# A change to a kernel

A Trainium2 kernel in raw Bass. Each change is traced through the code before it is run; then its result is given, and at the end why.

## The inputs

From the reference program:

~~~python
D_MODEL = 1024
BATCH = 1
SEQ = 512
DEPTH = 2
CHUNK = 64
N_EVEN = (DEPTH + 1) // 2
N_ODD = DEPTH // 2
EPS = 1e-6
POOL_WIDTH = D_MODEL // 2
POOL_WINDOWS = (2, 4, 8, 16)
POOL_N_GROUPS = len(POOL_WINDOWS)
POOL_GROUP = POOL_WIDTH // POOL_N_GROUPS
ATT_HEAD_DIM = 64
ATT_HEADS = (D_MODEL // 2) // ATT_HEAD_DIM
ATT_WIDTH = ATT_HEADS * ATT_HEAD_DIM
ATT_PREV_CHUNKS = 8
REL_CLIP = 256
MIX_IN = POOL_WIDTH + 3 * ATT_WIDTH
MIX_OUT = POOL_WIDTH + ATT_WIDTH
SSM_EXPAND = 2
SSM_D_INNER = SSM_EXPAND * D_MODEL
SSM_HEAD_DIM = 64
SSM_HEADS = SSM_D_INNER // SSM_HEAD_DIM
SSM_GROUPS = 8
SSM_HEADS_PER_GROUP = SSM_HEADS // SSM_GROUPS
SSM_D_STATE = 128
SSM_D_CONV = 4
SSM_CONV_DIM = SSM_D_INNER + 2 * SSM_GROUPS * SSM_D_STATE
SSM_IN = SSM_D_INNER + SSM_CONV_DIM + SSM_HEADS
DT_MIN = 0.001
DT_MAX = 0.1
MOE_GROUPS = 4
MOE_EXPERTS_PER_GROUP = 8
MOE_EXPERTS = MOE_GROUPS * MOE_EXPERTS_PER_GROUP
MOE_TOP_K = 2
MOE_D_FF = D_MODEL // 8
CTX_LEN = 256
GRID_W = 64
def setup_inputs(seed=0):
    out = dict(first_inputs(seed))
    for name, value in second_inputs(seed + 1).items():
        if name != "x":
            out[name + "_2"] = value
    return out
def setup_inputs(seed=0):
    import zlib
    import numpy as np
    out = dict(_drawn_inputs(seed))
    spreads = {}
    factors = {'rel_bias': 3.024,
     'ssm_conv_b': 3.513,
     'moe_b_group': 4.255,
     'moe_b_expert': 4.02,
     'cf_conv_b_2': 8.0,
     'cf_ln_b_2': 8.0,
     'att_sink_2': 8.0}
    for name, (base, spread) in spreads.items():
        noise = np.random.default_rng([zlib.crc32(name.encode()), seed]).standard_normal(out[name].shape)
        drawn = base * np.exp(spread * noise) if base else spread * noise
        out[name] = jnp.asarray(drawn.astype(out[name].dtype))
    for name, factor in factors.items():
        out[name] = (out[name] * factor).astype(out[name].dtype)
    return out
~~~

## The kernel

This version passes the check below. Parts that the changes do not touch are left out, as marked.

~~~python
from contextlib import ExitStack, contextmanager
import concourse.bass as bass
from concourse import mybir
F32 = mybir.dt.float32
ALU = mybir.AluOpType
ACT = mybir.ActivationFunctionType
AX = mybir.AxisListType.X
P = 128
S = 512
L = 256
D = 1024
KD = D // P
EPS = 1e-6
RING = 8
# ... lines 15 to 58 left out
class Count:
    def __init__(self, eng, key, sems, old, new):
        self.eng, self.key, self.sems, self.old, self.new = eng, key, sems, old, new
        self.n, self.local = {}, {}
        self.loop_name, self.i, self.last = None, None, None
    def landing(self, key, name):
        return self._bump(key, 16, name)
    def step(self, name=None):
        return self._bump(self.key, 1, name)
# ... lines 68 to 70 left out
        at = (key, self.loop_name, book[key])
# ... lines 72 to 77 left out
    def _value(self, at, lag=0):
# ... lines 79 to 85 left out
    def at(self, name, lag=0):
        return self._value(self.old[name], lag) if self.old else 1
    def own(self):
        return self._value(self.last)
    def doer(self, name):
        return self.sems(self.old[name][0] if self.old else self.key)
# ... lines 92 to 94 left out
        self.local, self.last = {}, None
# ... lines 96 to 102 left out
        self.last = (self.key, None, self.n.get(self.key, 0)) if self.n.get(self.key) else None
class Ring:
    def __init__(self, lane):
        self.lane, self.n, self.l, self.parts, self.cut = lane, 0, 0, [], None
    def next(self):
        if self.lane.loop_name is None:
            n = self.n
            self.n += 1
            if self.cut is None:
                return n % RING, ("use", n), self._flat(n - RING), 0
            slot = (n - self.cut) % RING2
            back = n - RING2 if n - RING2 >= self.cut else self.cut - 1 - (self.cut - 1 - slot) % RING
            return slot, ("use", n), self._flat(back), 0
        loop, l = self.lane.loop_name, self.l
        self.l += 1
        per = self.lane.old.get(("ring", loop), RING)
        back, lag = (l - RING, 0) if l >= RING else (l - RING + per, 1)
        return (self.n + l) % RING, ("use", loop, l), ("use", loop, back), lag
    def _flat(self, n):
        for start, per, count, loop in self.parts:
            if start <= n < start + per * count:
                return ("use", loop, (n - start) % per)
        return ("use", n) if n >= 0 else None
# ... lines 126 to 129 left out
    def leave(self, loop, count):
        self.lane.new[("ring", loop)] = self.l
# ... lines 132 to 134 left out
def program(nc, a, out, upto, old, new):
    ctx = ExitStack()
    with ctx:
# ... lines 138 to 147 left out
        ring = sb("ring", [P, RING, KD, P])
# ... lines 149 to 157 left out
        w_sum = ring[:, RING2:RING, :, :].rearrange("p a k n -> p (a k) n")
        AW = 29344
        arena = sb("arena", [P, AW])
# ... lines 161 to 173 left out
        tensor_done, scalar_done, vector_done, gpsimd_done = (
            sems("tensor_done"), sems("scalar_done"), sems("vector_done"), sems("gpsimd_done"))
# ... lines 176 to 188 left out
        weights_landed = [sems(f"weights_{i}") for i in range(RING)]
# ... lines 190 to 203 left out
        for _n, _w in (("zero", 1), ("one", 1), ("warm", 1), ("eps", 1), ("eps2", 1), ("mod", 96), ("mod2", 96), ("A", 8), ("A2", 8),
# ... lines 205 to 225 left out
        def bank(name):
            return psum[:, old.get(("bank", name), 0), :]
# ... lines 228 to 300 left out
        held.append([ring[:, i].rearrange("p k n -> p (k n)") for i in (RING2, RING2 + 1)]
# ... lines 302 to 304 left out
        spare_tiles = [ring[:, 0:3].rearrange("p a k n -> p (a k n)"), ring[:, 3:6].rearrange("p a k n -> p (a k n)"),
# ... lines 306 to 309 left out
        CTX_FIRST = [("att_k", 0), ("att_v", 0), ("att_q", 0)]
        CTX_LAST = [("att_q", 1), ("att_q", 2), ("att_q", 3), ("cf_g", 0), ("cf_a", 0)]
# ... lines 312 to 378 left out
        pT_context = w_sum.rearrange("p m n -> p (m n)")[:, 2 * S:4 * S].rearrange("p (a b) -> p a b", b=S)
# ... lines 380 to 421 left out
        COL = dict(ret_q=0, ret_k=512, ret_v=1024, ret_z=1536, sc_b=2048, sc_c=2560, sc_x=3072, sc_z=3584, cf_a=4096,
                   cf_g=4608, cf_z=5120, att_q=5632, att_k=6144, att_v=6272, att_z=6400, gates=6912)
        KEYS = (("att_k", 0), ("att_v", 0))
        def first_pairs(l):
            cf = lambda c: (("cf_g", l, c), ("cf_a", l, c))
            q = lambda c: (("att_q", l, c), ("att_q", l, c + 1))
            return [cf(0), q(0), cf(1), q(2), cf(2), cf(3)]
# ... lines 429 to 441 left out
        def pairs(l):
            return first_pairs(l) + late_pairs(l)
        def after(a):
            some = first_pairs(a[1]) if a[0] in ("cf_g", "att_q") else late_pairs(a[1])
# ... lines 446 to 452 left out
        def before_sums(a):
            order = [p[0] for l in range(2) for p in pairs(l) if (p[0][0] == "by") == (a[0] == "by")]
            i = order.index(a)
            return order[i - 1] if i else None
        def depth(a):
            return 2 if a[0] == "by" else 4
        def sum_tile(a):
            return by_sum if a[0] == "by" else w_sum
        def blocks(a):
            if a[0] == "att_q" or a[0] in ("cf_g", "cf_a") and not ctx_here(*a):
# ... lines 463 to 468 left out
        def cu_parts(l, c, h):
            row = cu[c][:, 15:15 + S].rearrange("p (b h n) -> p h b n", h=2, n=P)[:, h]
            return [(row, 0, 2)] + ([(cu[c][:, 15 + CO + P * h:15 + CO + P * h + P].unsqueeze(1), 2, 3)] if ctx_here("cf_g", l, c) else [])
        def half4(t, h):
            return t.rearrange("p k n -> p (k n)").rearrange("p (j h n) -> p h j n", h=2, n=P)[:, h]
        def pair_dst(a):
            n, l, c = a[0], a[1], a[2]
            return {"ret_q": (rq, ("rq", l, c)), "ret_k": (rk, ("rk", l, c)), "ret_v": (rv, ("rv", l, c)),
                    "sc_c": (sc_in[:, 0, :], ("sc_cc", l, c)), "sc_x": (sc_in[:, 1, :], ("sc_xx", l, c)),
                    "sc_b": (sc_in[:, 0, :], ("sc_bb", l, c)), "att_q": (q_[:, c % 4, :], ("q_raw", l, c))}.get(n, (None, None))
# ... lines 479 to 494 left out
        def jobname(*x):
            return ("job",) + x
# ... lines 497 to 522 left out
        def _(eng):
            pe = Count(eng, "tensor_done", sems, old, new)
# ... lines 525 to 527 left out
            def job(*name):
                name = jobname(*name)
                if pe.loop_name is None:
# ... lines 531 to 537 left out
                    if b in held:
                        eng.wait_ge(pe.doer(("free",) + held[b]), pe.at(("free",) + held[b]))
                else:
# ... lines 541 to 543 left out
                    if b in st["in"]:
                        eng.wait_ge(pe.doer(("free",) + st["in"][b]), pe.at(("free",) + st["in"][b]))
                    else:
                        last = old.get(("lastjobs", pe.loop_name), {})
                        if b in last:
                            eng.wait_ge(pe.doer(("free",) + last[b]), pe.at(("free",) + last[b], lag=1))
# ... lines 550 to 553 left out
            def take(name=None):
                slot, use, _, _ = slots.next()
                if name is not None:
                    new[("slot", name)] = slot
                    new[("use", name)] = use
                eng.wait_ge(weights_landed[slot], pe.at(("landed",) + use))
                return ring[:, slot], ("freed",) + use
# ... lines 561 to 574 left out
            def pair(a, b, src, ready=None, between=None):
                nb = blocks(a)
                wa, used_a = take(a)
                wb, used_b = take(b)
# ... lines 579 to 585 left out
                low = lambda h: lambda k: flat(T3_first[:, k, :], nb) if h and a[0] in ("cf_g", "att_q") else halved(src[:, k, :], h, nb)
                high = lambda h: lambda k: halved(src[:, kd_ + k, :], h, nb)
                total = lambda j: lambda k: flat(T_[:, j, k, :], nb)
                s = lambda j: sum_tile(a)[:, kd_ * j:kd_ * j + kd_, :]
                x, x_full = job(*b, "0")
                if ready == "m":
                    for c in range(4):
                        eng.wait_ge(vector_done, pe.at(("mrg", a[1], c)))
# ... lines 594 to 600 stand in the diff
                        eng.wait_ge(vector_done, pe.at(("mrg", a[1], c)))
                w, w_full = job(*a, "0")
                product(w, wa[:, kd_:2 * kd_, :], high(0), True, ("P2", a))
# ... lines 604 to 626 stand in the diff
                    eng.wait_ge(vector_done, pe.at(("T4", ready, a[1])))
                product(x, wb[:, kd_:2 * kd_, :], total(2), False, [x_full, used_a, used_b])
            quads = {}
            def quad_part(q, kp):
                if kp == 0:
                    quads[q] = job("quad", q)
# ... lines 633 to 650 left out
            def norm_sum(name, src_n=KD, c=False, x=True):
# ... lines 652 to 661 left out
                for k in range(src_n):
# ... lines 663 to 672 left out
                    last = [("sq_used", name, k)]
                    if k == src_n - 1:
                        last.append(bc[1] if c else bx[1])
                    mm.then_inc(tensor_done, pe.step(last))
# ... lines 677 to 846 left out
            two = {}
# ... lines 848 to 855 left out
            def pair_head(g, n):
                a_, b_ = pair_jobs(g, n)
                wa, wb = take(("wa", g, n)), take(("wb", g, n))
                x = job(*b_[1:])
                half_product(x[0], wa[0][:, 0:4, :], low(0), True, ("Q1", g, n))
                w = job(*a_[1:])
                half_product(w[0], wa[0][:, 4:8, :], high(0), True, ("Q2", g, n))
                two[g, n] = wa, wb, x
            def pair_middle(g, n, beside=None):
                sums, st_ = pair_sum_tile(g, n), "A" if g == "A" else "ssm"
                wa, wb, x = two[g, n]
                z = job("ssm_z", g, n)
                eng.wait_ge(gpsimd_done, pe.at(("S1", "ssm", g, n)))
# ... lines 869 to 871 left out
                eng.wait_ge(gpsimd_done, pe.at(("S2", "ssm", g, n)))
                eng.wait_ge(vector_done, pe.at(("T2", st_)))
                half_product(x[0], sums[:, 4:8, :], total(g, 1), False, ("Q6", g, n))
                eng.wait_ge(scalar_done, pe.at(("copy_3", "ssm", g, n)))
                eng.wait_ge(gpsimd_done, pe.at(("S4", "ssm", g, n)))
                half_product(z[0], sums[:, 8:12, :], high(1), False, ("Q3", g, n))
                eng.wait_ge(scalar_done, pe.at(("copy_2", "ssm", g, n)))
                eng.wait_ge(gpsimd_done, pe.at(("S3", "ssm", g, n)))
                eng.wait_ge(vector_done, pe.at(("T3", st_)))
                half_product(x[0], wb[0][:, 0:4, :], low(1), False, ("Q7", g, n))
                if beside:
                    beside()
            def pair_tail(g, n):
                wa, wb, x = two[g, n]
                eng.wait_ge(vector_done, pe.at(("C22", "ssm", g, n)))
                eng.wait_ge(vector_done, pe.at(("T4", "A" if g == "A" else "ssm")))
                half_product(x[0], wb[0][:, 4:8, :], total(g, 2), False, [x[1], wa[1], wb[1]])
# ... lines 889 to 921 left out
            def scoresA(h):
                po, c = 64 * (h % 2), h // 2
                eng.wait_ge(scalar_done, pe.at(("qkA", c)))
                eng.wait_ge(scalar_done, pe.at(("qkA", 4 + c)))
                for t in range(4):
                    b, full = job("scA", h, t)
                    n = P * (t + 1)
                    nc.tensor.matmul(b[:, 0:n], qk[po:po + 64, c, t * P:(t + 1) * P],
                                            qk[po:po + 64, 4 + c, 0:n], start=True, stop=True).then_inc(tensor_done, pe.step(full))
# ... lines 931 to 936 left out
            for h in range(8):
# ... lines 938 to 950 left out
                po = 64 * (h % 2)
                for t in range(4):
                    mm = nc.tensor.matmul(b[po:po + 64, t * P:S], vTok[:, t, 64 * h:64 * h + 64],
# ... lines 954 to 1074 left out
            if stage_on(6):
                eng.wait_ge(small_landed, pe.at("small"))
                for l in range(2 if upto > 6 else 1):
# ... lines 1078 to 1105 left out
                    for n, q in KEYS:
                        linear((n, l, q), h_, c=l == 1, ready=("b2", l) if n == "att_k" else None)
# ... lines 1108 to 1110 left out
                    for i, (one, two) in enumerate(first_pairs(l)):
# ... lines 1112 to 1204 left out
                    def ret_kv(h):
                        eng.wait_ge(scalar_done, pe.at(("rk_tok", l, h)))
                        eng.wait_ge(gpsimd_done, pe.at(("rv_w", l, h)))
# ... lines 1208 to 1216 left out
                    def ret_out(h):
                        eng.wait_ge(scalar_done, pe.at(("rv_tok", l, h)))
                        eng.wait_ge(vector_done, pe.at(("rsc", l, h)))
                        eng.wait_ge(gpsimd_done, pe.at(("rq_w", l, h)))
# ... lines 1221 to 1289 left out
        def _(eng):
            sp = Count(eng, "sync_none", sems, old, new)
            slots = Ring(sp)
            outstanding = {}
            def put(src, dst=None):
                slot, use, before, lag = slots.next()
# ... lines 1296 to 1298 left out
                eng.dma_start(to, src).then_inc(weights_landed[slot], sp.landing(f"weights_{slot}", ("landed",) + use))
# ... lines 1300 to 1316 left out
            def expert_put(l, *some):
                for e in some:
# ... lines 1319 to 1322 left out
                            eng.wait_ge(tensor_done, sp.at(("full",) + (jobname("ssm", 7, "z1", "x") if l else jobname("cT", KD - 1))))
                    elif e == 2:
                        eng.wait_ge(tensor_done, sp.at(("full",) + jobname("out" + "AM"[l], 0, "x")))
                    elif e == 4:
                        eng.wait_ge(tensor_done, sp.at(("full",) + jobname("quad", QUAD_MOE[l])))
                    elif e == 5:
                        eng.wait_ge(tensor_done, sp.at(("full",) + jobname("h_tok", l, 3, 1)))
# ... lines 1330 to 1334 left out
                    elif e % HELD == 4:
                        eng.dma_start(ring[:, RING2:RING2 + 2].rearrange("p s k n -> p (s k n)"), w[:, 0:2 * D]).then_inc(expert_landed[4], sp.landing("expert_4", None))
# ... lines 1337 to 1417 left out
        def _(eng):
            ac = Count(eng, "scalar_done", sems, old, new)
# ... lines 1420 to 1429 left out
            def evac(job_, out_, n=S, rows=None, name=None):
                j = jobname(*job_)
                eng.wait_ge(ac.doer(("full",) + j), ac.at(("full",) + j))
# ... lines 1433 to 1437 left out
                eng.wait_ge(tensor_done, ac.at(("full",) + j))
                act(out_, bank(j)[:, 0:n], ACT.Tanh, scale=0.5).then_inc(scalar_done, ac.step(name))
            def squares(name, src, wait, n=KD, ctxs=None, first=0):
                for k in range(first, first + n):
                    wait(k)
                    prev = sq_state["hist"]
                    if len(prev) >= 2:
                        eng.wait_ge(ac.doer(("sq_used",) + prev[-2]), ac.at(("sq_used",) + prev[-2]))
                    if n == 1 and prev:
                        eng.wait_ge(ac.doer(("sq_used",) + prev[-1]), ac.at(("sq_used",) + prev[-1]))
# ... lines 1448 to 1452 left out
            def squares_of(kind, l, first):
                squares(("b2", 1) if kind == "b2" else "fin2", lambda k: xT[:, k, :],
                        lambda k: eng.wait_ge(vector_done, ac.at(("x_new", l + 1, k))), n=2, first=first,
# ... lines 1456 to 1465 left out
                    eng.wait_ge(tensor_done, ac.at(("full",) + j))
# ... lines 1467 to 1497 left out
                    eng.wait_ge(tensor_done, ac.at(("full",) + jobname("turn", QUAD_ORDER[QUAD_ORDER.index(q) - 1])))
# ... lines 1499 to 1534 left out
                eng.wait_ge(tensor_done, ac.at(("full",) + j))
# ... lines 1536 to 1546 left out
            for h in range(8):
                for t in range(4):
                    j = jobname("ptA", h, t)
                    eng.wait_ge(tensor_done, ac.at(("full",) + j))
                    if h >= 1:
                        eng.wait_ge(tensor_done, ac.at(("full",) + jobname("oA", h - 1)))
# ... lines 1553 to 1556 left out
                po = 64 * (h % 2)
                evac(("oA", h), aT[po:po + 64, 4 + h // 2, :], rows=(po, po + 64), name=("oA_c", h))
# ... lines 1559 to 1581 left out
                        eng.wait_ge(tensor_done, ac.at(("full",) + j))
# ... lines 1583 to 1601 left out
            if stage_on(3):
# ... lines 1603 to 1611 left out
                act(dtT[0:32, 1, :], dtT[0:32, 1, :], ACT.Ln, bias=col("one", rows=32)).then_inc(scalar_done, ac.step("dt_ln"))
# ... lines 1613 to 1627 left out
                def z_gate(g, zz):
# ... lines 1629 to 1631 left out
                    eng.wait_ge(ac.doer(("full",) + j), ac.at(("full",) + j))
# ... lines 1633 to 1648 left out
                        eng.wait_ge(tensor_done, ac.at(("full",) + j))
# ... lines 1650 to 1686 left out
                eng.wait_ge(tensor_done, ac.at(("full",) + j))
# ... lines 1688 to 1699 left out
                eng.wait_ge(tensor_done, ac.at(("full",) + j))
                act(rstd[:, 0:S], bank(j), ACT.Ln, bias=col("eps2"), scale=1.0 / D).then_inc(scalar_done, ac.step(("free",) + j))
                j = jobname("ss", "fin1", "x")
                eng.wait_ge(tensor_done, ac.at(("full",) + j))
# ... lines 1704 to 1707 left out
            if stage_on(6):
# ... lines 1709 to 1714 left out
                act(col("lgt", 0, 16), col("lgt", 0, 16), ACT.Ln, bias=col("one")).then_inc(scalar_done, ac.step("lgt"))
                zn = {"n": 0}
                def z_tanh_halves(z, order):
# ... lines 1718 to 1721 left out
                    for tag in order:
                        j = jobname(*z, tag)
                        eng.wait_ge(ac.doer(("full",) + j), ac.at(("full",) + j))
                        act(halved(zt(n), int(tag), nb), flat(bank(j), nb), ACT.Tanh, scale=0.5).then_inc(scalar_done, ac.step(("zt", n, tag)))
                def copies(a, b, beside=None):
                    w = blocks(a) * P
                    last = before(a)
                    x, z = bank(jobname(*b, "0")), bank(jobname(*a, "1"))
                    eng.wait_ge(tensor_done, ac.at(("P1", a)))
                    if last:
                        eng.wait_ge(vector_done, ac.at(("C22", last)))
# ... lines 1733 to 1735 left out
                    eng.wait_ge(tensor_done, ac.at(("P6", a)))
                    if last:
                        eng.wait_ge(vector_done, ac.at(("C12", last)))
                    copy(part_sum[:, 1, 0:w], x[:, 0:w]).then_inc(scalar_done, ac.step(("copy_2", a)))
                    eng.wait_ge(tensor_done, ac.at(("P5", a)))
# ... lines 1741 to 1746 left out
                    eng.wait_ge(tensor_done, ac.at(("full",) + j))
                    copy(halved(dst, 0, nb), flat(bank(j), nb)).then_inc(scalar_done, ac.step([("free",) + j, name + ("0",)]))
                for l in range(2 if upto > 6 else 1):
# ... lines 1750 to 1755 left out
                    for (n, q), to, name in zip(KEYS, (k_raw, v_raw), ("k_raw", "v_raw")):
# ... lines 1757 to 1762 left out
                    def cf_tanh(c):
                        eng.wait_ge(vector_done, ac.at(("cu_free", l, c)))
                        for h in range(2):
                            j = jobname("cf_g", l, c, "01"[h])
                            eng.wait_ge(ac.doer(("full",) + j), ac.at(("full",) + j))
# ... lines 1768 to 1777 left out
                    if cx:
                        eng.wait_ge(vector_done, ac.at(("cu_free", 0, 0)))
                        j = jobname("cf_g", 0, 0, "c")
                        eng.wait_ge(tensor_done, ac.at(("full",) + j))
                        act(cu[0][:, 15 + CO:15 + CO + L], bank(j)[:, 0:L], ACT.Tanh, scale=0.5).then_inc(scalar_done, ac.step([("free",) + j, ("cf_t", 0, 0, "c")]))
                    for i, (one, two) in enumerate(first_pairs(l)):
                        copies(one, two, beside=v_tok_out if i == 0 else None)
                        if one[0] == "cf_g":
                            cf_tanh(one[2])
                        else:
                            evac_half(two)
# ... lines 1789 to 1803 left out
                            eng.wait_ge(tensor_done, ac.at(("full",) + j))
# ... lines 1805 to 1811 left out
                        eng.wait_ge(tensor_done, ac.at(("full",) + jn))
# ... lines 1813 to 1822 left out
                            eng.wait_ge(tensor_done, ac.at(("full",) + jobname("av", l, rounds[r - 2][0])))
# ... lines 1824 to 1827 left out
                            eng.wait_ge(tensor_done, ac.at(("full",) + jn))
# ... lines 1829 to 1845 left out
                    def ret_decay(h):
# ... lines 1847 to 1850 left out
                        else:
                            eng.wait_ge(gpsimd_done, ac.at(("rq_w", l, h - 1)))
# ... lines 1853 to 1895 left out
                    for k in range(4):
                        eng.wait_ge(vector_done, ac.at(("cf_nd", l, k)))
                        if k == 0:
                            for pn, pk in sq_state["hist"]:
                                eng.wait_ge(ac.doer(("sq_used", pn, pk)), ac.at(("sq_used", pn, pk)))
# ... lines 1901 to 1919 left out
                    def gate_tanh(m, c, i, order):
# ... lines 1921 to 1925 left out
                        for tag in order:
                            j = jobname("gate", l, c, i, tag)
                            eng.wait_ge(ac.doer(("full",) + j), ac.at(("full",) + j))
# ... lines 1929 to 1949 left out
        def _(eng):
            ve = Count(eng, "vector_done", sems, old, new)
# ... lines 1952 to 1962 left out
            def full(*name):
                j = jobname(*name)
                eng.wait_ge(ve.doer(("full",) + j), ve.at(("full",) + j))
                return bank(j), ("free",) + j
            def landed(name):
                slot = old.get(("slot", name), 0)
                eng.wait_ge(weights_landed[slot], ve.at(("landed",) + old.get(("use", name), ("use", 0))))
                return ring[:, slot]
            def w_sums(a, b):
                wa, wb = landed(a), landed(b)
                last = before_sums(a)
                kd_, to = depth(a), sum_tile(a)
                if last:
                    eng.wait_ge(tensor_done, ve.at(("P5", last)))
                    eng.wait_ge(tensor_done, ve.at(("P6", last)))
                tt(to[:, 0:kd_, :], wb[:, 0:kd_, :], wb[:, kd_:2 * kd_, :], ALU.add).then_inc(vector_done, ve.step(("S1", a)))
                eng.wait_ge(vector_done, ve.own())
                tt(to[:, kd_:2 * kd_, :], to[:, 0:kd_, :], wa[:, 0:kd_, :], ALU.subtract).then_inc(vector_done, ve.step(("S2", a)))
                tt(wb[:, 0:kd_, :], wa[:, 0:kd_, :], wb[:, 0:kd_, :], ALU.subtract).then_inc(vector_done, ve.step(("S3", a)))
            def w_sum_4(a, b):
                slot = old.get(("slot", a), 0)
                last = before_sums(a)
                kd_, to = depth(a), sum_tile(a)
                if last:
                    eng.wait_ge(tensor_done, ve.at(("P3", last)))
                eng.wait_ge(vector_done, ve.at(("S2", a)))
                tt(to[:, 2 * kd_:3 * kd_, :], ring[:, slot, kd_:2 * kd_, :], to[:, kd_:2 * kd_, :], ALU.subtract).then_inc(vector_done, ve.step(("S4", a)))
            def combine(a, b, mid=None, late=None):
                nb = blocks(a)
                w = nb * P
                nxt = after(a)
                dst, name = pair_dst(a)
                ja0, ja1, jb0, jb1 = jobname(*a, "0"), jobname(*a, "1"), jobname(*b, "0"), jobname(*b, "1")
                eng.wait_ge(tensor_done, ve.at(("P2", a)))
                eng.wait_ge(scalar_done, ve.at(("copy_1", a)))
                if a[0] == "ret_q" and a[2]:
                    eng.wait_ge(gpsimd_done, ve.at(("rq_w", a[1], a[2] - 1)))
                to = flat(bank(ja0), nb) if dst is None else halved(dst, 0, nb)
                tt(to, flat(bank(ja0), nb), flat(part_sum[:, 0, :], nb), ALU.add).then_inc(vector_done, ve.step(
# ... lines 2002 to 2008 stand in the diff
                dst_b, name_b = pair_dst(b)
                to = flat(bank(jb1), nb) if dst_b is None else halved(dst_b, 1, nb)
                tt(to, flat(bank(jb0), nb), flat(part_sum[:, 0, :], nb), ALU.add).then_inc(vector_done, ve.step(
                    [("C22", a), ("full",) + jb1 if dst_b is None else name_b + ("1",)]))
                if late:
                    late()
                eng.wait_ge(tensor_done, ve.at(("P3", a)))
# ... lines 2016 to 2022 stand in the diff
                back = lambda x: x.rearrange("p (j r) -> p r j", r=4)
                if q < 6:
                    tt(back(col("mod", 16 * q, 16)), b[:, 0:16].rearrange("p (r j) -> p r j", j=4),
                       back(V("ada_b", 16 * q, 16)), ALU.add).then_inc(vector_done, ve.step([free, ("quad", q)]))
                    return
                bv = b[:, 0:32].rearrange("p (r v j) -> p r v j", v=2, j=4)
# ... lines 2029 to 2059 left out
            v.memset(col("one"), 1.0).then_inc(vector_done, ve.step())
# ... lines 2061 to 2071 left out
            eng.wait_ge(tensor_done, ve.at(("full",) + jobname("xT", KD - 1)))
# ... lines 2073 to 2078 left out
            def half_sums(to, st_):
                tt(to[:, 0], half(0, 1), half(0, 0), ALU.subtract).then_inc(vector_done, ve.step(("T1", st_)))
                eng.wait_ge(vector_done, ve.own())
                tt(to[:, 1], half(4, 1), to[:, 0], ALU.subtract).then_inc(vector_done, ve.step(("T2", st_)))
                eng.wait_ge(vector_done, ve.own())
                tt(to[:, 2], half(4, 0), to[:, 1], ALU.subtract).then_inc(vector_done, ve.step(("T4", st_)))
            def half_sum_3(st_):
                tt(half(0, 1), half(4, 1), half(0, 1), ALU.subtract).then_inc(vector_done, ve.step(("T3", st_)))
# ... lines 2087 to 2105 left out
            eng.wait_ge(tensor_done, ve.at(("full",) + jobname("inA", 1, "x")))
# ... lines 2107 to 2109 left out
            def pooling(g):
# ... lines 2111 to 2126 left out
                tt(other[:, 0:16], other[:, 16:32], src[:, 16:32], ALU.subtract).then_inc(vector_done, ve.step())
                stt(other[:, 32:16 + S], cur[:, 32:16 + S], 1.0 / WIN[g], src[:, 32:16 + S], ALU.mult, ALU.subtract).then_inc(vector_done, ve.step())
# ... lines 2129 to 2149 left out
                        eng.wait_ge(tensor_done, ve.at(("full",) + jobname("ptA", h - 2, t)))
# ... lines 2151 to 2188 left out
            def route(l):
# ... lines 2190 to 2200 left out
                tt(r1[:, :, 0:4], G, bc(m, 4), ALU.subtract).then_inc(vector_done, ve.step())
# ... lines 2202 to 2235 left out
                tt(rs_[:, 4, :], rs_[:, 3, :], rs_[:, 2, :], ALU.subtract).then_inc(vector_done, ve.step(("top2", l)))
# ... lines 2237 to 2258 left out
                tt(e_col[0:32, 3:4], e_col[0:32, 2:3], e_col[0:32, 1:2], ALU.subtract).then_inc(vector_done, ve.step())
# ... lines 2260 to 2277 left out
                tt(in_one[:, :, :], passed[:, :, 0:STEPS], passed[:, :, 1:STEPS + 1], ALU.subtract).then_inc(vector_done, ve.step())
# ... lines 2279 to 2357 left out
            if stage_on(3):
# ... lines 2359 to 2377 left out
                            eng.wait_ge(tensor_done, ve.at(("full",) + jobname("cb", g - 1, 3)))
# ... lines 2379 to 2412 left out
                def arg(h, t):
# ... lines 2414 to 2417 left out
                    ts(g_seg[:, h % 4, SOFF[t]:SOFF[t] + S - t * P], acs_b[:, h % 2, t * P:S],
                       dtTok[:, t, 32 + h:33 + h], 0.0, ALU.subtract, ALU.min).then_inc(vector_done, ve.step(("arg", h)))
# ... lines 2420 to 2468 left out
                        eng.wait_ge(tensor_done, ve.at(("full",) + jobname("ssm", 0, "z1", "x")))
# ... lines 2470 to 2558 left out
            if stage_on(6):
# ... lines 2560 to 2562 left out
                stt(col("lg", 0, 16), col("small", 0, 16), 0.0, col("lgt", 0, 16), ALU.min, ALU.subtract).then_inc(vector_done, ve.step())
# ... lines 2564 to 2581 left out
                for l in range(2 if upto > 6 else 1):
# ... lines 2583 to 2585 left out
                    if l:
                        modulated(("b2", l), V("norm_w_2", 8 * l, 8), M2(1, 0, 8), lambda k: M2(0, k), lambda k: xT[:, k, :],
                                  ctx_part=(M2(1, 0, 8, 1), lambda k: M2(0, k, 1, 1)))
                    lo0, lo1 = half4(hT[:, 0:4, :], 0), half4(hT[:, 0:4, :], 1)
                    hi0, hi1 = half4(hT[:, 4:8, :], 0), half4(hT[:, 4:8, :], 1)
                    rows_of = lambda j: T_sum[:, j].rearrange("p k (b n) -> p (k b) n", n=P)
                    eng.wait_ge(vector_done, ve.own())
# ... lines 2593 to 2602 stand in the diff
                            v.memset(cu[c][:, o:o + 15], 0.0).then_inc(vector_done, ve.step([("cu_free", l, c)]))
                    if cx:
                        x_between()
                    cw = lambda k, c: V(f"cf_conv_w_2{'ab'[l]}", 4 * k + c)
                    def glu(c):
                        for h in (1, 0):
                            eng.wait_ge(scalar_done, ve.at(("cf_t", l, c, "01"[h])))
# ... lines 2610 to 2629 left out
                    eng.wait_ge(ve.doer(("sq_used", ("b2", l), KD - 1)), ve.at(("sq_used", ("b2", l), KD - 1)))
# ... lines 2631 to 2642 left out
                    first = first_pairs(l)
# ... lines 2644 to 2648 left out
                    combine(*first[0], late=rotate_k)
                    glu(0)
                    taps(3)
                    combine(*first[1], mid=lambda: taps(3))
                    taps(4 if cx else 7)
                    combine(*first[2], mid=lambda: taps(6 if cx else 3), late=lambda: (rotate_q(0), rotate_q(1)))
                    glu(1)
                    taps(3 if cx else 1)
                    combine(*first[3], mid=lambda: taps(3))
                    taps(4 if cx else 7)
                    combine(*first[4], mid=lambda: taps(6 if cx else 3), late=lambda: (rotate_q(2), rotate_q(3)))
                    glu(2)
                    taps(3 if cx else 1)
                    combine(*first[5], mid=lambda: taps(6 if cx else 5), late=lambda: taps(3))
                    glu(3)
                    rounds = [(n, j) for n in x_tiles(l) for j in range(2)]
                    def att_max(r, n, j):
# ... lines 2666 to 2670 left out
                            eng.wait_ge(tensor_done, ve.at(("full",) + jobname("pt2", l, *rounds[r - 3], 4)))
# ... lines 2672 to 2689 left out
                        tt(col("stat", 16 * q + 12, 4), sink, col("stat", 16 * q, 4), ALU.subtract).then_inc(vector_done, ve.step(("nm2", l, n, j)))
# ... lines 2691 to 2706 left out
                    for r, (n, j) in enumerate(rounds):
# ... lines 2708 to 2719 left out
                        if r + 2 == len(rounds):
                            w_sums(*todo[0])
                            eng.wait_ge(tensor_done, ve.at(("full",) + jobname("pt2", l, n, j, 4)))
                            tt(rows_of(0), lo1, lo0, ALU.subtract).then_inc(vector_done, ve.step(("T1", "h", l)))
                            eng.wait_ge(vector_done, ve.own())
                            tt(rows_of(1), hi1, rows_of(0), ALU.subtract).then_inc(vector_done, ve.step(("T2", "h", l)))
                    zn["n"] += 4
                    eng.wait_ge(tensor_done, ve.at(("full",) + jobname("att_z", l, *z_parts(l, len(rounds) - 2)[0])))
                    tt(lo1, hi1, lo1, ALU.subtract).then_inc(vector_done, ve.step(("T3", "h", l)))
                    eng.wait_ge(vector_done, ve.own())
                    tt(rows_of(2), hi0, rows_of(1), ALU.subtract).then_inc(vector_done, ve.step(("T4", "h", l)))
                    eng.wait_ge(tensor_done, ve.at(("full",) + jobname("av", l, rounds[-1][0])))
                    w_sum_4(*todo[0])
# ... lines 2733 to 2801 left out
                    def ret_center(h):
                        for tag, o, w in parts(cx):
                            b, free = full("rm", l, h, tag)
                            stt(rnd[:, o:o + w], b[:, 0:w], 1.0 / P, ro[:, o:o + w], ALU.mult, ALU.subtract).then_inc(vector_done, ve.step([free, ("rnd", l, h, tag)]))
# ... lines 2806 to 2837 left out
                    def cf_center():
                        banks = [(o, w) + full("lm", l, tag) for tag, o, w in parts(cx, CO)]
                        for k in range(4):
                            for o, w, b, free in banks:
                                t_ = br[:, 8 + k, o:o + w]
                                stt(t_, b[:, 0:w], 1.0 / (4 * P), t_, ALU.mult, ALU.subtract).then_inc(vector_done, ve.step([("cf_nd", l, k)] + ([free] if k == 3 else [])))
# ... lines 2844 to 2877 left out
                    def merged_sums(k0, k1):
                        eng.wait_ge(vector_done, ve.own())
                        tt(part(1, k0, k1), side(4 + k0, 4 + k1, 1), part(0, k0, k1), ALU.subtract).then_inc(vector_done, ve.step(("T2", "m", l)))
                        tt(side(k0, k1, 1), side(4 + k0, 4 + k1, 1), side(k0, k1, 1), ALU.subtract).then_inc(vector_done, ve.step(("T3", "m", l)))
                        eng.wait_ge(vector_done, ve.own())
                        tt(part(2, k0, k1), side(4 + k0, 4 + k1, 0), part(1, k0, k1), ALU.subtract).then_inc(vector_done, ve.step(("T4", "m", l)))
                    def branch_sums(i):
# ... lines 2885 to 2889 left out
                        tt(to(0), at(0, 1), at(0, 0), ALU.subtract).then_inc(vector_done, ve.step())
                        eng.wait_ge(vector_done, ve.own())
                        tt(to(1), at(2, 1), to(0), ALU.subtract).then_inc(vector_done, ve.step(("T2", ("by", i), l)))
                        tt(at(0, 1), at(2, 1), at(0, 1), ALU.subtract).then_inc(vector_done, ve.step(("T3", ("by", i), l)))
                        eng.wait_ge(vector_done, ve.own())
                        tt(to(2), at(2, 0), to(1), ALU.subtract).then_inc(vector_done, ve.step(("T4", ("by", i), l)))
                    n = 0
                    w_sums(*todo[19])
                    w_sum_4(*todo[19])
                    for i in BY_ORDER:
                        branch_sums(i)
                        for c in (0, 2, 4, 6):
# ... lines 2902 to 2904 left out
                            if n == 30:
                                full("gate", l, 7, i, "0")
                                tt(part(0, 0, 4), side(0, 4, 1), side(0, 4, 0), ALU.subtract).then_inc(vector_done, ve.step(("T1", "m", l)))
# ... lines 2908 to 2956 left out
        def _(eng):
            po = Count(eng, "gpsimd_done", sems, old, new)
            g_ = nc.gpsimd
            def moe(l):
                token_limit, pair_limit, row_limit = eng.to_reg(S - 1), eng.to_reg(2 * S - 1), eng.to_reg(EXPERTS * P - 1)
                def fetch(i):
                    if i >= DEEP:
                        eng.wait_ge(tensor_done, po.at(("rows_used", l, i - DEEP)))
                    s, q = ORDER[i], i % DEEP
                    eng.indirect_dma_start(rows[:, q, :], None, h_dram[l],
                                           bass.IndirectOffsetOnAxis(ap=pair_u[:, 0, s:s + 1], axis=0), bounds_check=token_limit,
                                           oob_is_err=False).then_inc(rows_landed[q], po.landing(f"rows_{q}", ("rows", l, i)))
                def spare(j):
                    if j >= 2:
                        eng.wait_ge(tensor_done, po.at(("step_done", l, STATIC + j - 2)))
                    elif j:
                        eng.wait_ge(tensor_done, po.at(("full",) + jobname("h_tok", l, 3, 1)))
                        eng.wait_ge(vector_done, po.at(("w_slot", l)))
                        if l == 0:
                            g_.memset(spare_tiles[2], 0.0).then_inc(gpsimd_done, po.step())
                            g_.memset(spare_tiles[3], 0.0).then_inc(gpsimd_done, po.step("spare_clear"))
                            eng.wait_ge(gpsimd_done, po.at("spare_clear"))
                    else:
                        eng.wait_ge(tensor_done, po.at(("full",) + jobname("quad", QUAD_MOE[l])))
                    for h in range(2):
                        q = 2 * (j % 2) + h
                        eng.indirect_dma_start(spare_tiles[q], None, a[f"moe_w_{l}"].rearrange("e p n -> (e p) n"),
                                               bass.IndirectOffsetOnAxis(ap=spare_u[:, 2 * j + h:2 * j + h + 1], axis=0),
                                               bounds_check=row_limit,
                                               oob_is_err=False).then_inc(spare_landed[q], po.landing(f"spare_{q}", ("spare", l, j, h)))
                eng.wait_ge(h_rows_stored, 64 * (l + 1))
                eng.wait_ge(vector_done, po.at(("token_u", l)))
                for i in range(DEEP):
                    fetch(i)
                eng.wait_ge(vector_done, po.at(("spare_u", l)))
# ... lines 2992 to 2995 left out
                for i in range(STEPS):
# ... lines 2997 to 2999 left out
                    eng.wait_ge(vector_done, po.at(("y_rows", l, i)))
                    eng.indirect_dma_start(y_dram[l], bass.IndirectOffsetOnAxis(ap=pair_u[:, 1, s:s + 1], axis=0),
                                           y_rows[:, q, :], None, bounds_check=pair_limit,
                                           oob_is_err=False).then_inc(y_stored[q], po.landing(f"y_stored_{q}", ("y_out", l, i)))
                    if s >= STATIC and s + 2 < STEPS:
                        spare(s + 2 - STATIC)
            def pair_sums(g, n):
                to = pair_sum_tile(g, n)
                slot = [old.get(("slot", (w, g, n)), 0) for w in ("wa", "wb")]
                for w, s_ in zip(("wa", "wb"), slot):
                    eng.wait_ge(weights_landed[s_], po.at(("landed",) + old.get(("use", (w, g, n)), ("use", 0))))
                wa, wb = ring[:, slot[0]], ring[:, slot[1]]
                used = pair_before(g, n, 2)
                if used:
                    for q in ("Q5", "Q6", "Q3"):
                        eng.wait_ge(tensor_done, po.at((q,) + used))
                g_.tensor_tensor(to[:, 0:4, :], wb[:, 0:4, :], wb[:, 4:8, :], ALU.add).then_inc(gpsimd_done, po.step(("S1", "ssm", g, n)))
                eng.wait_ge(gpsimd_done, po.own())
                g_.tensor_tensor(to[:, 4:8, :], to[:, 0:4, :], wa[:, 0:4, :], ALU.subtract).then_inc(gpsimd_done, po.step(("S2", "ssm", g, n)))
                eng.wait_ge(gpsimd_done, po.own())
                g_.tensor_tensor(to[:, 8:12, :], wa[:, 4:8, :], to[:, 4:8, :], ALU.subtract).then_inc(gpsimd_done, po.step(("S4", "ssm", g, n)))
                g_.tensor_tensor(wb[:, 0:4, :], wa[:, 0:4, :], wb[:, 0:4, :], ALU.subtract).then_inc(gpsimd_done, po.step(("S3", "ssm", g, n)))
# ... lines 3022 to 3031 left out
            def query_decay(l, h):
                eng.wait_ge(vector_done, po.at(("rq", l, h)))
                eng.wait_ge(scalar_done, po.at(("q_decay", l, h)))
                if h:
                    eng.wait_ge(tensor_done, po.at(("ro_done", l, h - 1)))
                for d in range(2):
                    g_.tensor_tensor(rq_w[:, d, :, :], rq[:, 0:S].rearrange("p (t n) -> p t n", n=P),
                                     q_decay[:, d, :].unsqueeze(1).broadcast_to([P, 4, P]), ALU.mult).then_inc(gpsimd_done, po.step(("rq_w", l, h)))
            def value_decay(l, h):
                eng.wait_ge(scalar_done, po.at(("rv_tok", l, h)))
                eng.wait_ge(vector_done, po.at(("wc", l)))
                if h:
# ... lines 3044 to 3051 stand in the diff
def host_constants():
    import numpy as np
    p = np.arange(P)[:, None]
    t = {}
    t["ident"] = np.eye(P)
    t["causal"] = (np.arange(P)[None, :] >= p) * 1.0
# ... lines 3058 to 3137 left out
~~~

## The check

Each version is built for the chip and then run in the instruction-level simulator with its race detector on. The run must end, and the outputs must be finite and agree with the reference within bounds. A version can fail by a data race, a semaphore race, a deadlock, NaN or inf, wrong values, a read of memory that it has not written, or a refusal by the build. The simulator fills memory that was never written with NaN and refuses most reads of bytes that still belong to an earlier tile.

## Change 1, to the kernel above

~~~diff
--- before.py
+++ after.py
@@ -594,7 +594,7 @@
                 product(x, wa[:, 0:kd_, :], low(0), True, ("P1", a))
                 if ready == "m":
                     z, z_full = job(*a, "1")
-                    eng.wait_ge(vector_done, pe.at(("S1", a)))
+                    eng.wait_ge(pe.doer(("S1", a)), pe.at(("S1", a)))
                     eng.wait_ge(vector_done, pe.at(("T1", ready, a[1])))
                     product(z, s(0), total(0), True, ("P5", a))
                     for c in range(4, 8):
@@ -604,23 +604,23 @@
                 if between:
                     between()
                 eng.wait_ge(scalar_done, pe.at(("copy_1", a)))
-                eng.wait_ge(vector_done, pe.at(("S2", a)))
+                eng.wait_ge(pe.doer(("S2", a)), pe.at(("S2", a)))
                 if ready:
                     eng.wait_ge(vector_done, pe.at(("T2", ready, a[1])))
                 product(x, s(1), total(1), False, ("P6", a))
                 if ready != "m":
                     z, z_full = job(*a, "1")
-                    eng.wait_ge(vector_done, pe.at(("S1", a)))
+                    eng.wait_ge(pe.doer(("S1", a)), pe.at(("S1", a)))
                     product(z, s(0), total(0), True, ("P5", a))
                 if pair_dst(b)[0] is None:
                     job(*b, "1")
                 eng.wait_ge(scalar_done, pe.at(("copy_2", a)))
-                eng.wait_ge(vector_done, pe.at(("S3", a)))
+                eng.wait_ge(pe.doer(("S3", a)), pe.at(("S3", a)))
                 if ready:
                     eng.wait_ge(vector_done, pe.at(("T3", ready, a[1])))
                 product(x, wb[:, 0:kd_, :], low(1), False, ("P7", a))
                 eng.wait_ge(scalar_done, pe.at(("copy_3", a)))
-                eng.wait_ge(vector_done, pe.at(("S4", a)))
+                eng.wait_ge(pe.doer(("S4", a)), pe.at(("S4", a)))
                 product(z, s(2), high(1), False, ("P3", a))
                 eng.wait_ge(vector_done, pe.at(("C22", a)))
                 if ready:
@@ -2002,7 +2002,7 @@
                     [("C11", a), ("full",) + ja0 if dst is None else ("free",) + ja0]))
                 if mid:
                     mid()
-                if nxt:
+                if nxt and nxt[0][0] not in ("cf_g", "att_q"):
                     w_sums(*nxt)
                 eng.wait_ge(tensor_done, ve.at(("P7", a)))
                 eng.wait_ge(scalar_done, ve.at(("copy_3", a)))
@@ -2016,7 +2016,7 @@
                 to = flat(bank(ja1), nb) if dst is None else halved(dst, 1, nb)
                 tt(to, flat(bank(ja1), nb), flat(part_sum[:, 1, :], nb), ALU.add).then_inc(vector_done, ve.step(
                     [("C12", a)] + ([("full",) + ja1] if dst is None else [("free",) + ja1, name])))
-                if nxt:
+                if nxt and nxt[0][0] not in ("cf_g", "att_q"):
                     w_sum_4(*nxt)
             def quad_add(q):
                 b, free = full("turn", q)
@@ -2593,10 +2593,7 @@
                     tt(rows_of(0), lo1, lo0, ALU.subtract).then_inc(vector_done, ve.step(("T1", "first", l)))
                     eng.wait_ge(vector_done, ve.own())
                     tt(rows_of(1), hi1, rows_of(0), ALU.subtract).then_inc(vector_done, ve.step(("T2", "first", l)))
-                    eng.wait_ge(tensor_done, ve.at(("full",) + jobname("att_k", l, 0, "x")))
-                    w_sums(*first_pairs(l)[0])
                     tt(T3_first.rearrange("p k (b n) -> p (k b) n", n=P), hi1, lo1, ALU.subtract).then_inc(vector_done, ve.step(("T3", "first", l)))
-                    w_sum_4(*first_pairs(l)[0])
                     tt(rows_of(2), hi0, rows_of(1), ALU.subtract).then_inc(vector_done, ve.step(("T4", "first", l)))
                     for c in range(4):
                         for o in (0, 15 + S) + ((15 + CO + L,) if cx else ()):
@@ -3044,8 +3041,29 @@
                     eng.wait_ge(tensor_done, po.at(("kv_done", l, h - 1)))
                 for d, t0, t1, c in ((0, 0, 4, 0), (1, 0, 5, 2), (0, 4, 5, 1), (0, 5, 6, 0), (1, 5, 6, 3)):
                     g_.tensor_scalar(rv_w[:, t0:t1, P * d:P * d + P], rv_tok[:, t0:t1, :], col("wc", 4 * c + h), None, ALU.mult).then_inc(gpsimd_done, po.step(("rv_w", l, h)))
+            def first_sums(a, b):
+                slot = [old.get(("slot", w), 0) for w in (a, b)]
+                for w, s_ in zip((a, b), slot):
+                    eng.wait_ge(weights_landed[s_], po.at(("landed",) + old.get(("use", w), ("use", 0))))
+                wa, wb = ring[:, slot[0]], ring[:, slot[1]]
+                last = before_sums(a)
+                if last:
+                    eng.wait_ge(tensor_done, po.at(("P5", last)))
+                    eng.wait_ge(tensor_done, po.at(("P6", last)))
+                else:
+                    eng.wait_ge(tensor_done, po.at(("full",) + jobname("att_k", 0, 0, "x")))
+                g_.tensor_tensor(w_sum[:, 0:4, :], wb[:, 0:4, :], wb[:, 4:8, :], ALU.add).then_inc(gpsimd_done, po.step(("S1", a)))
+                eng.wait_ge(gpsimd_done, po.own())
+                g_.tensor_tensor(w_sum[:, 4:8, :], w_sum[:, 0:4, :], wa[:, 0:4, :], ALU.subtract).then_inc(gpsimd_done, po.step(("S2", a)))
+                g_.tensor_tensor(wb[:, 0:4, :], wa[:, 0:4, :], wb[:, 0:4, :], ALU.subtract).then_inc(gpsimd_done, po.step(("S3", a)))
+                if last:
+                    eng.wait_ge(tensor_done, po.at(("P3", last)))
+                eng.wait_ge(gpsimd_done, po.at(("S2", a)))
+                g_.tensor_tensor(w_sum[:, 8:12, :], wa[:, 4:8, :], w_sum[:, 4:8, :], ALU.subtract).then_inc(gpsimd_done, po.step(("S4", a)))
             if stage_on(6):
                 for l in range(2 if upto > 6 else 1):
+                    for one, two in first_pairs(l):
+                        first_sums(one, two)
                     for h in range(4):
                         query_decay(l, h)
                         value_decay(l, h)
~~~

### Trace

1. The diff, in order.
 - Hunk 594: the `pair` wait for `("S1", a)` in the "m" case takes its semaphore from `pe.doer`.
 - Hunk 604: the same for S2, S1, S3 and S4.
 - Hunk 2002: `combine` skips `w_sums(*nxt)` when the next pair is `cf_g` or `att_q`.
 - Hunk 2016: the same for `w_sum_4(*nxt)`.
 - Hunk 2593: the Vector stream loses the `att_k` wait, `w_sums` and `w_sum_4` of the first pair, around the writes of `T3_first` and `rows_of(2)`.
 - Hunk 3044: GpSimd gains `first_sums`, which writes `w_sum[:, 0:12]` and `wb[:, 0:4]`. It is called for all six first pairs before the decays of each layer.

2. Hunks 594 and 604: does the PE wait on the right semaphore? `doer` returns `self.sems(self.old[name][0] if self.old else self.key)`, so the recorded key of the name selects it. `("S1", a)` for a first pair is now stepped by `po`, with key `gpsimd_done`. For late and "by" pairs it is still stepped by `ve`. `at(name)` takes the value from the same record. All four names are covered, and each has one producer. These waits agree.

3. Hunks 2002 and 2016: is any sum made twice or not at all? `after(a)` searches `first_pairs` for `cf_g`/`att_q` and `late_pairs` otherwise. For first pairs 0 to 4 the next name is `cf_g` or `att_q`, so Vector skips it and GpSimd makes it. `todo[0]` is summed by explicit calls in and after the attention rounds. The explicit call for `first_pairs(l)[0]` is removed and GpSimd covers it. The tail of `after` is left out, but its use is unchanged. Coverage is one maker per pair.

4. Hunk 3044, operands. Every operand is SBUF float32, `[128, 4, 128]`, and PSUM, which GpSimd cannot access, is not involved. `take` records no slot unless a name is passed, and `pair` calls `take(a)` and `take(b)`, so `("slot", a)` and `("use", a)` exist. `landed` on Vector used the same records.

5. Hunk 3044, first trip, l = 0, pair `("cf_g",0,0)`, `("cf_a",0,0)`. `last` is None, so GpSimd waits for both landings and for `full att_k 0 0 x`, the job the Vector stream waited for. S1 writes `w_sum[0:4]`, `po.own()` closes it, S2 reads it and writes `w_sum[4:8]`. S3 overwrites `wb[0:4]`, which S1 read and which the own wait has completed. S4 waits for S2, then writes `w_sum[8:12]`. Internally closed.

6. Middle trip, l = 0, pair 1 (`att_q` 0, 1). `last` is pair 0. P5 has read `w_sum[0:4]` and P6 has read `w_sum[4:8]` before S1. S4 of pair 0 also reads `w_sum[4:8]`, which S2 of pair 1 overwrites. The own wait after S1 of pair 1 counts every earlier GpSimd increment, S4 of pair 0 included. P3 of `last` guards `w_sum[8:12]`. This holds.

7. Engine change, last l = 0 pair to l = 1 pair 0. Now the earlier S4 is a Vector read of `w_sum[4:8]`, and P5/P6 of `last` do not imply it, because the PE waits for S4 only before P3. Could GpSimd's S2 overtake it? GpSimd also waits for the landings of the l = 1 pair. Those DMAs reuse ring slots whose `freed` increments come from later PE products, after many "by" pairs and after P3 of `last`. P3 waited for that S4. The put order is left out, but nothing printed opens this path.

8. Layer handover from Vector to GpSimd the other way: `w_sums(*todo[0])` waits P5 and P6 of the sixth first pair. Does it overwrite `w_sum[4:8]` before GpSimd's S4 of that pair has read it? `w_sums(*todo[0])` stands in round `len(rounds) - 2`, after all first-pair combines on Vector. `combine(*first[5])` waits P3 of that pair, which follows the PE wait for its S4. Closed.

9. Can the new GpSimd order deadlock? All six `first_sums` precede `query_decay(l, 0)`. They need landings, P5, P6 and P3 of earlier pairs. The PE's first pairs need S1 to S4, the T sums and Scalar copies. The decay results are awaited in `ret_kv` and `ret_out`, after the first pairs. No cycle shows.

10. `pT_context` lies on `w_sum` elements 1024 to 2047, which includes k = 8 to 11, the S4 area. It is filled in attention, after the PE has issued P3 of the sixth pair. GpSimd's last S4 write precedes that P3. Closed.

11. Hunk 2593, waits that left. The block after the change reads:
 - `tt(rows_of(0), lo1, lo0, ...)`, T1
 - `eng.wait_ge(vector_done, ve.own())`
 - `tt(rows_of(1), hi1, rows_of(0), ...)`, T2
 - `tt(T3_first..., hi1, lo1, ...)`, T3
 - `tt(rows_of(2), hi0, rows_of(1), ...)`, T4.
 T4 reads `rows_of(1)`, that is `T_sum[:, 1]`, 4 x 128 columns or more on 128 partitions, written by T2. What orders them? Before the change `w_sums` issued S1 and then waited `ve.own()`, whose value lies above T2's. `w_sum_4` waited for S2 as well. Both went with the calls. If T2 raises `vector_done` to n, T3 raises it to n+1, and T4 starts with no wait for n anywhere between.

12. Does queue order or the intervening T3 close it? The Trainium skill's VectorE page says that DRAIN does not make a same-engine read-after-write safe and that a semaphore is needed. It reports that one intervening DVE op removed the stale read in its measurements, so silicon might give right values. That is an observation and not a completion edge. `branch_sums` and `merged_sums` have the same T2, T3, T4 order, and both put `eng.wait_ge(vector_done, ve.own())` before T4 despite the T3 between. Step 11 has no such line. The detector therefore sees a write and a read of `T_sum[:, 1]` with no semaphore between them, for l = 0 and again for l = 1.

13. Other users of the lost `att_k` wait: `T3_first` is written earlier than before. Its address is left out. For l = 1 the norm that Vector waited for in `modulated` follows earlier PE work, and nothing printed shows a second conflict.

14. Forecast. The GpSimd sums and the doer changes hold together. The first fault met is the unordered T2 write and T4 read of `rows_of(1)` on Vector, present on every schedule because the wait is absent from the stream. It should be reported as a data race rather than as wrong values.

Verdict before the run: it fails with a data race (chance of passing: 6 in 100).

### Result

The version failed with a data race.

~~~text
RaceCondition: Single-core race (core 0)
READ(arena) without proper synchronization with prior op WRITE(arena) which is DVE instruction #1286, but this READ is only synchronized with DVE instructions through #1285.
Prior Instruction I-20301 : DVE TensorTensor wait:S[vector_done]>=1285 out=[dt.float32@arena_set+26272:[[29344, 128], [1, 1536]]] in=[dt.float32@hT_set+3200:[[6144, 128], [256, 12], [1, 128]], dt.float32@arena_set+24736:[[29344, 128], [1, 1536]]] op=AluOpType.subtract  update:S[vector_done]++1
Current Instruction I-20303 : DVE TensorTensor out=[dt.float32@arena_set+27808:[[29344, 128], [1, 1536]]] in=[dt.float32@hT_set+3072:[[6144, 128], [256, 12], [1, 128]], dt.float32@arena_set+26272:[[29344, 128], [1, 1536]]] op=AluOpType.subtract  update:S[vector_done]++1
  Fi
~~~

## Trying a fix

Step 11 found this: I-20301 is T2, write #1286 at arena+26272; I-20303 is T4, which reads those elements with only #1285 covered. The message is cut after that. T4 needs a vector-completion wait; only this block lost one, since `branch_sums` and `merged_sums` keep theirs.

~~~diff
--- before.py
+++ after.py
@@ -2595,4 +2595,5 @@
                     tt(rows_of(1), hi1, rows_of(0), ALU.subtract).then_inc(vector_done, ve.step(("T2", "first", l)))
                     tt(T3_first.rearrange("p k (b n) -> p (k b) n", n=P), hi1, lo1, ALU.subtract).then_inc(vector_done, ve.step(("T3", "first", l)))
+                    eng.wait_ge(vector_done, ve.own())
                     tt(rows_of(2), hi0, rows_of(1), ALU.subtract).then_inc(vector_done, ve.step(("T4", "first", l)))
                     for c in range(4):
~~~

The new wait counts T3 and therefore T2 before T4 reads `rows_of(1)`, in both layers. It adds no increment, so every recorded count stays, and it waits only for earlier Vector work, so it cannot form a cycle. The remaining risk is a second conflict hidden so far: `T3_first` written without the `att_k` wait, a left-out helper that leaned on the waits inside `w_sums`, or the handover at l = 1. The printed lines show none, so a pass is likelier. Chance of passing: 75 in 100.

The patched version failed with a data race.

~~~text
RaceCondition: Single-core race (core 0)
WRITE(ring) without proper synchronization with prior op READ(ring) which is DVE instruction #2458, but this WRITE is only synchronized with DVE instructions through #2456.
Prior Instruction I-22756 : DVE TensorTensor wait:S[vector_done]>=2374 out=[dt.float32@ring_set+7168:[[8192, 128], [1, 512]]] in=[dt.float32@ring_set+4608:[[8192, 128], [1, 512]], dt.float32@ring_set+6656:[[8192, 128], [1, 512]]] op=AluOpType.subtract  update:S[vector_done]++1
Current Instruction I-25860 :  PL TensorTensor wait:S[gpsimd_done]>=167 out=[dt.float32@ring_set+6656:[[8192, 128], [1, 512]]] in=[dt.float32@ring_set+6144:[[8192, 128], [1, 512]], dt.float32@ring_set+2048:[[8192, 128], [1, 512]]] op=AluOpType.subtract  update:S[gpsimd_done]++1
~~~

### A second try, on top of the first

The run shows the first fault gone: T4 is not named. Another fault that it hid now shows, the one step 7 argued away. I-22756 is Vector's #2458: it writes `ring` at 7168, eight blocks of 128 past 6144, and reads 6656, so it is S4 of the last l = 0 pair reading `w_sum[:, 4:8]`. I-25860 is GpSimd's S2 of `first_pairs(1)[0]`: it writes 6656 with Vector covered only to #2456. `first_sums` waits for P5 and P6, and in `pair` the wait for S4 comes after P6, before P3; the landings do not supply it. With Vector as maker of both, the `ve.own()` wait after S1 covered this. The GpSimd sums set it off. A wait for S4 of `last`, by its recorded engine, supplies the edge before S2; waiting for P3 there would ask for more.

~~~diff
--- before.py
+++ after.py
@@ -3052,4 +3052,5 @@
                     eng.wait_ge(tensor_done, po.at(("P5", last)))
                     eng.wait_ge(tensor_done, po.at(("P6", last)))
+                    eng.wait_ge(po.doer(("S4", last)), po.at(("S4", last)))
                 else:
                     eng.wait_ge(tensor_done, po.at(("full",) + jobname("att_k", 0, 0, "x")))
~~~

The wait names the reader itself, so GpSimd's S2 comes after #2458. Within a layer it asks only for GpSimd's own earlier S4. At the handover it asks for a Vector sum that the PE needs before P3 of an l = 0 pair, so no cycle shows, and no count moves. S1's target is covered through P6, S4's through P3, and the reverse handover through `combine`. What remains is a fault later in l = 1 or in left-out lines. Chance of passing: 82 in 100.

The patched version passed the check.

The run confirms that both waits together pass the check; the patched version was not run on a chip. The last patch cures the handover and keeps the sums on GpSimd. It gives up overlap of S1 with the earlier S4; a wait just before S2 would do. The first try's "only this block lost one" is false: `combine` lost `w_sums` with its `ve.own()` too. Its "The printed lines show none" is false as well: `first_sums` lacked the S4 wait.

## Why change 1 failed

The deciding rule is the message's: where two compute instructions, not both on the PE, touch the same bytes and one of them writes, the later one must be ordered, by a wait, a chain of waits or an explicit drain, after the completion of the earlier one. Before the change, `ve.own()` in `w_sums` and the S2 wait in `w_sum_4` covered T4. The VectorE page also says that the DRAIN does not make a same-engine read-after-write safe. Yet it measured that one intervening DVE op removed the stale read, and T3 is such an op. Harm on a chip is therefore unclear, not run.

The second fault follows the same rule for a write after a read. P5 and P6 show that the PE has finished its own reads of `w_sum[:, 0:8]`; they say nothing of Vector's S4, which reads `w_sum[:, 4:8]` and which the PE awaits only before P3. Vector's `ve.own()` after S1 counted that read while Vector made all the sums that `pair` uses. GpSimd's own wait counts GpSimd's increments alone, so at the change of engine it has to wait for the reader's count or for an increment ordered after it, such as P3 of `last`.

The trace in hindsight. The forecast of a data race between T2 and T4 was right, and steps 11 and 12 decided it. Step 7 proved false: it named the right hazard but took the landings of the l = 1 pair to come after P3 of the last l = 0 pair, an inference from a put order that is left out. Step 14 was therefore wrong that the GpSimd sums hold together. Step 13 rested on the left-out address of `T3_first` and on a guess about the norm. The patched version does not restore the `att_k` wait on Vector, so its pass bears out step 13 in the simulator.

To carry over. When a block of instructions moves to another engine, list every `own()` and named wait inside it, and check the pairs of accesses left on the old engine that straddled the block and touch the same bytes, at least one of them a write; here T2 to T4 on Vector had no other cover. Where a shared tile passes between the engines, see that a wait covers the other engine's last access to the bytes, by its name or by an increment ordered after it; an order that rests on left-out lines is not shown.
